# A change to a kernel

A Trainium2 kernel in Tile. Each change is traced through the code before it is run; then its result is given, and at the end why.

## The inputs

From the reference program:

~~~python
D_MODEL = 1024
BATCH = 1
SEQ = 256
DEPTH = 1
CHUNK = 64
Q_BLOCK = 128
MEM_LEN = 256
EPS = 1e-6
DA_HEADS = 4
DA_QK_DIM = D_MODEL // 16
DA_V_DIM = 2 * DA_QK_DIM
DA_QK_COLS = DA_HEADS * 2 * DA_QK_DIM
DA_WIDTH = DA_HEADS * DA_V_DIM
GLA_HEADS = 4
GLA_K_DIM = D_MODEL // 16
GLA_V_DIM = D_MODEL // 8
GLA_QK_COLS = GLA_HEADS * GLA_K_DIM
GLA_WIDTH = GLA_HEADS * GLA_V_DIM
GLA_GATE_RANK = 16
GLA_TAU = 16.0
MIX_WIDTH = DA_WIDTH + GLA_WIDTH
IN_WIDTH = 2 * DA_QK_COLS + DA_WIDTH + 2 * GLA_QK_COLS + 2 * GLA_WIDTH + GLA_GATE_RANK
CROSS_HEADS = 4
CROSS_DIM = D_MODEL // CROSS_HEADS
N_GROUPS = 4
EXPERTS_PER_GROUP = 8
N_EXPERTS = N_GROUPS * EXPERTS_PER_GROUP
TOP_K = 2
D_EXPERT = D_MODEL // 2
EXPERT_BLOCK = 128
HEAD_DIM = 64
MOBA_HEADS = 8
MOBA_BLOCK = 256
MOBA_TOPK = 3
MOBA_Q_CHUNK = 8
DSA_HEADS = 8
DSA_TOPK = 256
DSA_Q_CHUNK = 16
IDX_HEADS = 8
IDX_DIM = 64
X_HEADS = 4
X_HEAD_DIM = 128
ROPE_THETA = 10000.0
RMS_EPS = 1e-6
N_BRANCH = 3
NEG_INF = -jnp.inf
def setup_inputs(seed=0):
    out = dict(first_inputs(seed))
    for name, value in second_inputs(seed + 1).items():
        if name != "x":
            out[name + "_2"] = value
    return out
def setup_inputs(seed=0):
    import zlib
    import numpy as np
    out = dict(_drawn_inputs(seed))
    spreads = {}
    factors = {'da_q_norm': 3.73,
     'lambda_k2': 5.096,
     'da_out_norm': 2.812,
     'gla_gate_b': 3.104,
     'gla_out_norm': 3.799,
     'norm_cross': 8.0,
     'norm_mem': 8.0,
     'cross_q_norm': 8.0,
     'cross_k_norm': 6.621,
     'b_group': 8.0,
     'b_expert': 4.527,
     'g_in_2': 7.54,
     'b_merge_2': 8.0,
     'g_mem_2': 8.0,
     'g_final_2': 2.67}
    for name, (base, spread) in spreads.items():
        noise = np.random.default_rng([zlib.crc32(name.encode()), seed]).standard_normal(out[name].shape)
        drawn = base * np.exp(spread * noise) if base else spread * noise
        out[name] = __import__('jax').numpy.asarray(drawn.astype(out[name].dtype))
    for name, factor in factors.items():
        out[name] = (out[name] * factor).astype(out[name].dtype)
    return out
~~~

## The kernel

This version passes the check below. Parts that the changes do not touch are left out, as marked.

~~~python
from contextlib import ExitStack, nullcontext
import numpy as np
import concourse.bass as bass
import concourse.tile as tile
from concourse import mybir
from concourse._compat import with_exitstack
F32 = mybir.dt.float32
F32R = mybir.dt.float32r
BF = mybir.dt.bfloat16
I32 = mybir.dt.int32
U8 = mybir.dt.uint8
OP = mybir.AluOpType
AF = mybir.ActivationFunctionType
AX = mybir.AxisListType
P = 128
T = 256
D = 1024
PSUM = bass.MemoryType.PSUM
NEG = -1e30
LAM_INIT = 0.8 - 0.6
PRIO = 400
V_MIX, V_CROSS, V_MEM, V_FFN, V_IN2, V_MEM2, V_MERGE = 0, 8, 16, 24, 32, 40, 48
V_DAQ, V_DAK, V_DAO, V_GLAO, V_CQ, V_CK = 72, 73, 74, 75, 76, 78
NVEC = 80
C_ID, C_U, C_IOTA, C_ROW, C_ONE, C_COS, C_SIN, C_CAUS = 0, 128, 256, 320, 321, 449, 577, 705
NCST = 961
M_TRI, M_BLK, M_MSK, M_PAIR = 0, 384, 640, 896
NMX = 898
def shape_constants():
# ... lines 30 to 32 left out
    same = (i[:, None] // 64) == (i[None, :] // 64)
    L = (same & (i[:, None] <= i[None, :])).astype(np.float32)
# ... lines 35 to 58 left out
def tile_layers(ctx: ExitStack, tc: tile.TileContext, A, out, dbg=None, upto=99):
    nc = tc.nc
    V, S, PE, G, SP = nc.vector, nc.scalar, nc.tensor, nc.gpsimd, nc.sync
    R1, R2, R3, UT, K2A, K2B = 5, 6, 1, 8, 26, 31
    REUSE = dict(reuse_waits="tile")
    const = ctx.enter_context(tc.tile_pool(name="const", bufs=1))
    small = ctx.enter_context(tc.tile_pool(name="small", bufs=4))
    ring1 = ctx.enter_context(tc.tile_pool(name="ring1", bufs=1))
    utp = ctx.enter_context(tc.tile_pool(name="utp", bufs=1))
    wspf = ctx.enter_context(tc.tile_pool(name="wspf", bufs=1))
    pmm = ctx.enter_context(tc.tile_pool(name="pmm", bufs=4, space=PSUM))
    psm = ctx.enter_context(tc.tile_pool(name="psm", bufs=4, space=PSUM))
    st = {"ring2": None, "n": 0, "floor": 10 ** 9}
    ORDER = "222222uuuu11111uuu3u"
    def unit(dt=F32):
        if st["ring2"] is None:
            return ring1.tile([P, 2048], dt, tag="w1", name="w1", bufs=R1)
        r = ORDER[st["n"] % len(ORDER)]
        st["n"] += 1
        if r == "u":
            return ut((P, 2048), dt)
        if r == "1":
            return ring1.tile([P, 2048], dt, tag="w1", name="w1", bufs=R1)
        if r == "2":
            return st["ring2"].tile([P, 2048], dt, tag="w2", name="w2", bufs=R2)
        return st["ring3"].tile([P, 2048], dt, tag="w3", name="w3", bufs=R3)
    def mmp(shape=(P, 512)):
        return pmm.tile(list(shape), F32, tag="mm", name="mm")
    def smp(shape=(P, 512)):
        return psm.tile(list(shape), F32, tag="sm", name="sm")
    def tiny(n, dt=F32):
        return small.tile([P, n], dt, tag=f"t{n}", name=f"t{n}", bufs=8 if n < 32 else 3)
    def k2(shape=(P, 512), dt=F32):
        return st["k2"].tile(list(shape), dt, tag="k2", name="k2")
    def ut(shape=(P, 2048), dt=F32, name="ut"):
        return utp.tile(list(shape), dt, tag="ut", name=name, bufs=UT)
    def dump(name, ap):
        if dbg is not None and name in dbg:
            SP.dma_start(dbg[name], ap)
    def open_layer(n, k2n, wn):
        st["wsp"] = tc.alloc_tile_pool(name="wsp" + n, bufs=wn, **REUSE)
        st["k2"] = tc.alloc_tile_pool(name="k2" + n, bufs=k2n, **REUSE)
    def close_layer():
        for k in ("k2", "wsp"):
            st[k].release()
    def w_units(W, c0, n, k0, nd, dmas=1):
        us = []
        for k in range(k0, k0 + nd, 4):
            u = unit()
            v = u[:, :4 * n].rearrange("p (d n) -> p d n", d=4)
            c = 4 // dmas
            for i in range(0, 4, c):
                SP.dma_start(v[:, i:i + c], W[(k + i) * P:(k + i + c) * P, c0:c0 + n].rearrange("(d p) n -> p d n", p=P))
            us.append(v)
        return us
    h = const.tile([P, 2, D], F32, name="h")
    cst = const.tile([P, NCST], F32, name="cst")
# ... lines 116 to 120 left out
        for tt in range(2):
            SP.dma_start(h[:, tt, b * 512:(b + 1) * 512], A["x"][tt * P:(tt + 1) * P, b * 512:(b + 1) * 512])
        us += w_units(A["w_in"], 0, 512, 4 * b, 4, 2)
    mx = tc.alloc_tile_pool(name="mx", bufs=1, **REUSE)
    vec_r = mx.tile([NVEC, P], F32, name="vec_r")
# ... lines 126 to 128 left out
    cstm = mx.tile([P, NMX], F32, name="cstm")
    wgr = mx.tile([P, 128], F32, name="wgr")
    gw = mx.tile([16, 256], F32, name="gw")
    gb = mx.tile([P, 256], F32, name="gb")
    wrt = mx.tile([P, 320], F32, name="wrt")
    brt = const.tile([P, 40], F32, name="brt")
    lamv = mx.tile([P, 4, 64], F32, name="lamv")
    ident = cst[:, C_ID:C_ID + P]
    tri = cstm[:, M_TRI:M_TRI + 384]
    ones = cst[:, C_ONE:C_ONE + P]
    iota = cst[:, C_IOTA:C_IOTA + 32]
    iota1 = cst[:, C_IOTA + 32:C_IOTA + 64]
    U = cst[:, C_U:C_U + P]
    vec = const.tile([P, NVEC], F32, name="vec")
# ... lines 143 to 145 left out
    hb = const.tile([P, 26], F32, name="hb")
# ... lines 147 to 149 left out
    junk_a = const.tile([P, 512], BF, name="junk_a")
    def col(i):
        return vec[:, i:i + 1]
# ... lines 153 to 170 left out
    def rsqrt2(x):
        y, q = tiny(2), tiny(2)
        V.tensor_scalar(y.bitcast(I32), x.bitcast(I32), -0.5, float(0x5f3759df), op0=OP.mult, op1=OP.add)
        for f in (3.0, 12.0, 768.0):
            for c in range(2):
                s = slice(c, c + 1)
                V.scalar_tensor_tensor(q[:, s], y[:, s], y[:, s], x[:, s], op0=OP.mult, op1=OP.mult)
            for c in range(2):
                s = slice(c, c + 1)
                V.scalar_tensor_tensor(y[:, s], q[:, s], f, y[:, s], op0=OP.subtract, op1=OP.mult)
        return y
    def row_ms(src):
        p = tiny(4)
        for b in range(2):
            S.activation(junk_a, src(0, b), AF.Square, scale=1 / 32, accum_out=p[:, 2 * b:2 * b + 1])
            V.scalar_tensor_tensor(junk_a, src(1, b), 1 / 1024, src(1, b), op0=OP.mult, op1=OP.mult,
                                   accum_out=p[:, 2 * b + 1:2 * b + 2])
        return p
    def row_stats(p):
        ss, ev = tiny(2), tiny(2)
        V.scalar_tensor_tensor(ss, p[:, 0:2], 1e-6, p[:, 2:4], op0=OP.add, op1=OP.add)
        G.tensor_scalar(ev, ss, 1e-6, None, op0=OP.mult)
        return rsqrt(ss, 1.0, 2, 0.0), ev
    def rows4(t=None):
        if t is not None:
            return lambda tt, b: t[:, tt, b * 512:(b + 1) * 512]
        ts = [[k2() for _ in range(2)] for _ in range(2)]
        return lambda tt, b: ts[tt][b]
    def load_rows(src):
        r = rows4()
        for tt in range(2):
            for b in range(2):
                SP.dma_start(r(tt, b), src[tt * P:(tt + 1) * P, b * 512:(b + 1) * 512])
        return r
    hss = {}
    def residual(ps, blk):
        for tt in range(2):
            hs = h[:, tt, blk * 512:(blk + 1) * 512]
            V.tensor_tensor(hs, ps[tt], hs, op=OP.add)
        if blk == 0:
            hss["p"] = tiny(4)
        for tt in range(2):
            S.activation(junk_a[:, :512], h[:, tt, blk * 512:(blk + 1) * 512], AF.Square, scale=1 / 32,
                         accum_out=hss["p"][:, 2 * blk + tt:2 * blk + tt + 1])
    def h_rs():
        ss = tiny(2)
        V.scalar_tensor_tensor(ss, hss["p"][:, 0:2], 1e-6, hss["p"][:, 2:4], op0=OP.add, op1=OP.add)
        return rsqrt2(ss)
    def scaled(xn, src, rs):
        for b in range(2):
            V.tensor_scalar(xn(0, b), src(0, b), rs[:, 0:1], None, op0=OP.mult)
            S.activation(xn(1, b), src(1, b), AF.Copy, scale=rs[:, 1:2])
        return xn
    def evac_split(hi, lo, ps, g=None):
        if g is None:
            S.activation(hi, ps, AF.Copy)
            V.tensor_tensor(lo, ps, hi.bitcast(F32), op=OP.subtract)
        else:
            st["ev"] = (S.activation(hi, ps, AF.Copy, scale=g),
                        V.scalar_tensor_tensor(lo, ps, g, hi.bitcast(F32), op0=OP.mult, op1=OP.subtract))
    def ut_pair():
        return ut((P, 8, T), F32R, "uh"), ut((P, 8, T), F32R, "ul")
    def feature_major(xn, v0, pair=None, qs=range(4)):
        uh, ul = pair or ut_pair()
        for q in qs:
            ps = smp((P, 2, T))
            for tt in range(2):
                for dd in range(2):
                    d = 2 * q + dd
                    PE.transpose(ps[:, dd, tt * P:(tt + 1) * P], xn(tt, d // 4)[:, d % 4 * P:(d % 4 + 1) * P], ident)
            for dd in range(2):
                d = 2 * q + dd
                evac_split(uh[:, d], ul[:, d], ps[:, dd], col(v0 + d))
        return uh, ul
    hsrc = rows4(h)
    def w_split(src, fill):
        d, n = src.shape[1:]
        if fill:
            wh = wspf.tile([P, d * n], F32R, tag="whf", name="whf", bufs=2)
            wl = wspf.tile([P, d * n], F32R, tag="wlf", name="wlf", bufs=2)
        else:
            wh = st["wsp"].tile([P, d * n], F32R, tag="whm", name="whm")
            wl = st["wsp"].tile([P, d * n], F32R, tag="wlm", name="wlm")
        wh = wh.rearrange("p (d n) -> p d n", d=d)
        wl = wl.rearrange("p (d n) -> p d n", d=d)
        with tc.high_priority(offset=0 if fill else max(0, min(PRIO, tc.cur_priority - st["floor"]))):
# ... lines 257 to 266 left out
        at = 0
# ... lines 268 to 290 left out
        def __init__(self, uT, W, c0, form):
            self.a, self.form, self.ps, self.k = (uT, W, c0), form, None, 0
            self.us = w_units(W, c0, 512, 0, 8)
        def run(self, n=8):
            n = min(n, 8 - self.k)
            self.ps = gemm(*self.a, 512, self.form, fill=1, ps=self.ps, part=(self.k, n), us=self.us)
            self.k += n
    def gemm_res(uT, W, then=None, halves=(0, 1)):
        ps = [None, None]
        for half in halves:
            for blk in range(2):
                ps[blk] = gemm(uT, W, blk * 512, 512, "A", ps=ps[blk], part=(4 * half, 4),
                               ends=(4 * halves[0], 4 * halves[1] + 3))
        for blk in range(2):
            residual(ps[blk], blk)
            if then:
                then(blk)
    W_IN = A["w_in"]
# ... lines 309 to 318 left out
    msk = mx.tile([P, 256], U8, name="msk")
# ... lines 320 to 326 left out
    grT = mx.tile([16, T], F32, name="grT")
    V.tensor_copy(grT, gps[:16, :T])
    zps = smp((P, 2, 256))
    for tt in range(2):
        PE.matmul(zps[:, tt], grT[:, tt * P:(tt + 1) * P], gw, start=True, stop=True)
    z, az = k2((P, 2, 256)), k2((P, 2, 256))
    for tt in range(2):
        V.scalar_tensor_tensor(z[:, tt], zps[:, tt], rs1[:, tt:tt + 1], gb, op0=OP.mult, op1=OP.add)
    V.scalar_tensor_tensor(az, z, -1.0, z, op0=OP.mult, op1=OP.max)
    S.activation(az, az, AF.Exp, scale=-1.0)
    S.activation(az, az, AF.Ln, bias=1.0)
    la = k2((P, 2, 256))
    V.scalar_tensor_tensor(la, z, 0.0, az, op0=OP.min, op1=OP.subtract)
# ... lines 340 to 344 left out
        V.tensor_scalar(dqT[f], dqps[f], col(V_DAQ), None, op0=OP.mult)
# ... lines 346 to 354 left out
    for tt in range(2):
# ... lines 356 to 361 left out
    V.tensor_scalar(sc_q, rq, 0.125, None, op0=OP.mult)
    V.tensor_scalar(ns_q, rq, -0.125, None, op0=OP.mult)
    Ex = ut((P, 4, 2, T), name="Ex")
    for tt in range(2):
# ... lines 366 to 375 left out
        for tt in range(2):
            V.tensor_tensor(kn_[tt], dkps[tt].rearrange("p (a b) -> p a b", a=8),
                            rk[:, 8 * tt:8 * tt + 8, None].to_broadcast([P, 8, 64]), op=OP.mult)
    Ub, ones_b = const.tile([P, P], BF, name="Ub"), const.tile([P, P], BF, name="ones_b")
# ... lines 380 to 385 left out
    def mem_T():
        mT.extend(feature_major(memx, V_MEM))
        mst.extend(row_stats(row_ms(memx)))
# ... lines 389 to 392 left out
    def mem_gemm(i, n=8):
        if i not in mf:
            mf[i] = Filler(mT, A["w_ckv"], i * 512, "A")
        mf[i].run(n)
    def mem_keys(blk):
        ps = mf[blk].ps
        ss4 = tiny(4)
        mkn[blk] = kn_ = [k2((P, 2, 256)) for _ in range(2)]
        for tt in range(2):
            S.activation(kn_[tt].rearrange("p a b -> p (a b)"), ps[tt], AF.Copy)
        for tt in range(2):
            for hh in range(2):
                S.activation(junk_a[:, :256], kn_[tt][:, hh], AF.Square, accum_out=ss4[:, 2 * tt + hh:2 * tt + hh + 1])
        rk = rsqrt(ss4, 1.0 / 256, 4, mst[1])
        for tt in range(2):
            G.tensor_tensor(kn_[tt], kn_[tt], rk[:, 2 * tt:2 * tt + 2, None].to_broadcast([P, 2, 256]), op=OP.mult)
    def mem_keys_T(blk):
        kn_ = mkn[blk]
        for hh in range(2):
            pt = smp((P, 2, T))
            for tt in range(2):
                for cc in range(2):
                    PE.transpose(pt[:, cc, tt * P:(tt + 1) * P], kn_[tt][:, hh, cc * P:(cc + 1) * P],
                                 ident)
            for cc in range(2):
                S.activation(kT[2 * blk + hh][:, cc], pt[:, cc], AF.Copy, scale=col(V_CK + cc))
    def mem_values(blk):
        ps = mf[2 + blk].ps
        if blk == 0:
            vvs.append(ut((P, 4, 512), name="vv"))
        for tt in range(2):
            S.activation(vvs[0][:, 2 * tt + blk], ps[tt], AF.Copy, scale=mst[0][:, tt:tt + 1])
    dkT = []
    for tt in range(2):
# ... lines 427 to 430 left out
        S.activation(x, ps, AF.Copy, scale=col(V_DAK))
        dkT.append(x)
    R1t = mx.tile([P, T], F32, name="R1t")
    ps = smp((P, 2, P))
    for tt in range(2):
# ... lines 436 to 439 left out
    lt = mx.tile([P, 64], F32, name="lt")
# ... lines 441 to 445 left out
    nlam = const.tile([P, 1], F32, name="nlam")
# ... lines 447 to 485 left out
    def diff_pT(tt):
        pT = []
        for kt in range(tt + 1):
            ps = smp((P, 4, P))
            for hd in range(4):
                PE.transpose(ps[:, hd], smt[tt][hd][0][:, kt * P:(kt + 1) * P], ident)
            p = k2((P, 4, P))
            S.activation(p, ps, AF.Copy)
            pT.append(p)
        pTd.append(pT)
# ... lines 496 to 500 left out
    V.scalar_tensor_tensor(gq, qps[0], 0.125, Rb, op0=OP.mult, op1=OP.mult)
    V.tensor_tensor(gk, qps[1], Rb, op=OP.mult)
    for o, x, e in ((qp, gq, e_pos), (qn, gq, e_neg), (qr, gq, e_run), (kn, gk, e_neg), (kp, gk, e_pos), (kd, gk, e_end)):
        V.tensor_tensor(o, x, e, op=OP.mult)
    gv = [k2() for _ in range(2)]
    vps2 = gemm(u1, W_IN, 2048, 512, "A")
    for tt in range(2):
        S.activation(gv[tt], vps2[tt], AF.Copy, scale=rs1[:, tt:tt + 1])
    diff_scores(1)
    aT = [k2((P, 4, P)) for _ in range(2)]
    for tt in range(2):
# ... lines 512 to 514 left out
        for hp in range(2):
            for w, (kk, qq) in enumerate(((kn, qp), (kp, qn))):
                for r in range(2):
                    rs_ = slice(64 * r, 64 * r + 64)
                    PE.matmul(pss[r][:, w, hp], kk[rs_, hp, tsl], qq[rs_, hp, tsl], start=True, stop=True)
        for r in range(2):
            for w in range(2):
                V.copy_predicated(aT[tt][:, r::2], msk[:, None, w * P:(w + 1) * P].to_broadcast([P, 2, P]), pss[r][:, w])
    kdT = k2((P, 2, 2, P))
    for tt in range(2):
        ps = smp((P, 2, P))
        for f in range(2):
            PE.transpose(ps[:, f], kd[:, f, tt * P:(tt + 1) * P], ident)
        S.activation(kdT[:, tt], ps, AF.Copy)
    mem_T()
    dv = [k2() for _ in range(2)]
    dps = gemm(u1, W_IN, 1024, 512, "A")
    for tt in range(2):
        S.activation(dv[tt], dps[tt], AF.Copy, scale=rs1[:, tt:tt + 1])
    diff_pT(0)
    state = [None]
    for c in range(3):
        rs_ = slice(64 * (c % 2), 64 * (c % 2) + 64)
        ps = smp((P, 2, P))
        for hp in range(2):
            for r in range(2):
                PE.matmul(ps[64 * r:64 * r + 64, hp], kdT[rs_, c // 2, hp, 64 * r:64 * r + 64],
                          gv[c // 2][rs_, (2 * hp + r) * P:(2 * hp + r + 1) * P], start=True, stop=True)
        s = k2((P, 2, P))
        if c == 0:
# ... lines 545 to 554 left out
    for tt in range(2):
        o = k2((P, 4, P))
        pss = [smp((P, 2, P)) for _ in range(2)]
        for hp in range(2):
            for r in range(2):
                hd = 2 * hp + r
                PE.matmul(pss[r][:, hp], aT[tt][:, hd], gv[tt][:, hd * P:(hd + 1) * P], start=True, stop=True)
            for cc in range(2):
                c = 2 * tt + cc
                for r in range(2) if c else ():
                    rs_ = slice(64 * r, 64 * r + 64)
                    PE.matmul(pss[r][64 * cc:64 * cc + 64, hp], qr[rs_, hp, c * 64:c * 64 + 64], state[c][rs_, hp],
                              start=False, stop=True, skip_group_check=True)
        for r in range(2):
            V.tensor_copy(o[:, r::2], pss[r])
# ... lines 570 to 583 left out
    for tt in range(2):
# ... lines 585 to 588 left out
        for hd in range(4):
            S.activation(junk_a[:, :P], ps[:, hd], AF.Square, scale=r8s[tt][:, hd, 0:1],
                         accum_out=ss4[:, 4 * tt + hd:4 * tt + hd + 1])
        dps4.append(ps)
    gt = []
    for tt in range(2):
        t = k2()
        S.activation(t, gps2[tt], AF.Tanh, scale=hr1[:, tt:tt + 1])
        V.scalar_tensor_tensor(t, t, 1.0, gps2[tt], op0=OP.add, op1=OP.mult)
        gt.append(t)
    for tt in range(2):
# ... lines 600 to 606 left out
    for tt in range(2):
# ... lines 608 to 615 left out
    def cat(b, src, g, tt):
        ps = smp((P, 4, P))
        for hd in range(4):
            PE.transpose(ps[:, hd], src[:, hd], ident)
        sl = (slice(None), slice(4 * b, 4 * b + 4), slice(tt * P, (tt + 1) * P))
        evac_split(ch[sl], cl[sl], ps, g)
    ch, cl = ut_pair()
    for tt in range(2):
        cat(1, og[tt], hb[:, 25:26], tt)
    for tt in range(2):
        cat(0, da[tt], hb[:, 24:25], tt)
    uc = []
    def uc_half(b):
        uc[:] = feature_major(hsrc, V_CROSS, uc or None, range(2 * b, 2 * b + 2))
    gemm_res((ch, cl), A["w_o"], uc_half, (1, 0))
    dump("h1", h)
# ... lines 632 to 651 left out
    for hd in range(4):
        for tt in range(2):
            PE.matmul(rq_ps[:, tt, hd:hd + 1], sq[hd][:, tt * P:(tt + 1) * P], ones[:, :1], start=True, stop=True)
    rq = rsqrt(rq_ps.rearrange("p a b -> p (a b)"), 1.0 / 256, 8, evc)
    sc_q, ns_q = tiny(8), tiny(8)
# ... lines 657 to 662 left out
    for hp in range(2):
        for tt in range(2):
# ... lines 665 to 673 left out
            for hh in range(2):
                j = 2 * hp + hh
                S.activation(e[:, hh], ps[:, hh], AF.Exp, bias=nb[:, hh:hh + 1],
                             scale=sc_q[:, 4 * tt + j:4 * tt + j + 1], accum_out=s2[:, hh:hh + 1])
            V.reciprocal(r2, s2)
            for hh in range(2):
# ... lines 680 to 684 left out
    for hd in range(4):
        ps = smp((P, 2, T))
        for tt in range(2):
            for mt in range(2):
                PE.transpose(ps[:, mt, tt * P:(tt + 1) * P], pt_in[hd][tt][:, mt * P:(mt + 1) * P], ident)
        p = wspf.tile([P, 2, T], F32, tag="whf", name="p", bufs=2)
        S.activation(p, ps, AF.Copy)
        ps = smp((P, 2, T))
        for dc in range(2):
# ... lines 694 to 699 left out
    lps = []
    def by_chunk(t):
        v = t.rearrange("p t (b f k) -> p t b k f", b=2, k=4)
        return lambda tt, d: v[:, tt, d // 4, d % 4]
    def rows_T(xfT, x, b):
        for q in range(2 * b, 2 * b + 2):
            ps = smp((P, 2, T))
            for tt in range(2):
                for dd in range(2):
                    d = 2 * q + dd
                    PE.transpose(ps[:, dd, tt * P:(tt + 1) * P], x(tt, d), ident)
            S.activation(xfT[:, 2 * q], ps[:, 0], AF.Copy, scale=col(V_FFN + 2 * q))
            V.tensor_scalar(xfT[:, 2 * q + 1], ps[:, 1], col(V_FFN + 2 * q + 1), None, op0=OP.mult)
    def logits(b):
        rows_T(xfT, by_chunk(h), b)
        if b == 0:
            lps.append(smp((P, 2, 40)))
        for d in range(4 * b, 4 * b + 4):
            for tt in range(2):
                PE.matmul(lps[0][:, tt], xfT[:, d, tt * P:(tt + 1) * P], wrt[:, d * 40:(d + 1) * 40], start=d + tt == 0,
                          stop=d == 7, skip_group_check=True)
    gemm_res((oh, ol), A["w_co"], logits)
    dump("h2", h)
    close_layer()
    mx.release()
    if upto <= 2:
        return
    moeb = tc.alloc_tile_pool(name="moeb", bufs=1, **REUSE)
    st["ring3"] = tc.alloc_tile_pool(name="ring3", bufs=1, **REUSE)
    st["ring2"] = tc.alloc_tile_pool(name="ring2", bufs=1, **REUSE)
    def mt(shape, name, dt=F32):
        return moeb.tile([P] + list(shape), dt, name=name)
    def bc(ap, n):
        return ap[:, :, None].to_broadcast([P, 2, n])
    xnt = mt([2, D], "xn")
    rs = row_stats(hss["p"])[0]
    for b in range(2):
        for tt in range(2):
            S.activation(rows4(xnt)(tt, b), hsrc(tt, b), AF.Copy, scale=rs[:, tt:tt + 1])
    xn = by_chunk(xnt)
    lg = mt([2, 40], "lg")
    for tt in range(2):
        V.scalar_tensor_tensor(lg[:, tt], lps[0][:, tt], rs[:, tt:tt + 1], brt, op0=OP.mult, op1=OP.add)
    vals, vale = mt([2, 8], "vals"), mt([2, 8], "vale")
    G.memset(vals, 3e38)
    G.memset(vale, 3e38)
    pen, mle, ml2 = mt([2, 8], "pen"), mt([2, 32], "mle"), mt([2, 32], "ml2")
    V.tensor_reduce(vals[:, :, 0:1], lg[:, :, :4], axis=AX.X, op=OP.max)
    for tt in range(2):
        V.match_replace(pen[:, tt], vals[:, tt], lg[:, tt, :8], 1e37)
    V.tensor_scalar(pen, pen, 1e36, NEG, op0=OP.is_lt, op1=OP.mult)
    V.tensor_tensor(mle.rearrange("p a (g e) -> p a g e", g=4), lg[:, :, 8:].rearrange("p a (g e) -> p a g e", g=4),
                    pen[:, :, :4, None].to_broadcast([P, 2, 4, 8]), op=OP.add)
    top = mt([2, 8], "top")
    for tt in range(2):
        V.max(top[:, tt], mle[:, tt])
    V.tensor_copy(vale[:, :, :2], top[:, :, :2])
    for tt in range(2):
        V.match_replace(ml2[:, tt], vale[:, tt], mle[:, tt], 1e37)
    M = mt([2, 32], "M", BF)
    V.tensor_scalar(M, ml2, 1e36, None, op0=OP.is_gt)
    pps = smp((P, 2, 32))
    PE.matmul(pps[:, 0], Ub, M[:, 0], start=True, stop=True)
    PE.matmul(pps[:, 1], ones_b, M[:, 0], start=True, stop=False)
    PE.matmul(pps[:, 1], Ub, M[:, 1], start=False, stop=True)
    pos, over = mt([2, 32], "pos"), mt([2, 32], "over")
    V.scalar_tensor_tensor(pos, pps, 1.0, M, op0=OP.add, op1=OP.mult)
    sel = {}
    def gather(q, half):
        if half == 0:
            Dm = moeb.tile([P, 2, 4, 32], F32, tag="Dm", name="Dm", bufs=2)
            for tt in range(2):
                V.tensor_tensor(Dm[:, tt], iota1[:, None, :].to_broadcast([P, 4, 32]),
                                pos[:, tt, 4 * q:4 * q + 4, None].to_broadcast([P, 4, 32]), op=OP.is_equal)
            sel[q] = (Dm, moeb.tile([P, 8, P], F32, tag="xg", name="xg", bufs=2))
        Dm, xg = sel[q]
        ps = smp((P, 4, P))
        for dd in range(4):
            for tt in range(2):
                PE.matmul(ps[:, dd], xn(tt, 4 * half + dd), Dm[:, tt].rearrange("p e s -> p (e s)"),
                          start=tt == 0, stop=tt == 1)
        for dd in range(4):
            d = 4 * half + dd
            if dd % 2:
                S.activation(xg[:, d], ps[:, dd], AF.Copy, scale=col(V_FFN + d))
            else:
                V.tensor_scalar(xg[:, d], ps[:, dd], col(V_FFN + d), None, op0=OP.mult)
    gather(0, 0)
    eg, se, pg = mt([2, 4], "eg"), mt([2], "se"), mt([2], "pg")
    V.tensor_tensor(eg, lg[:, :, :4], vals[:, :, 0:1].to_broadcast([P, 2, 4]), op=OP.subtract)
    S.activation(eg, eg, AF.Exp)
    V.tensor_reduce(se, eg, axis=AX.X, op=OP.add)
    gate, den = mt([2, 32], "gate"), mt([2], "den")
    V.tensor_tensor(gate, mle, vale[:, :, 0:1].to_broadcast([P, 2, 32]), op=OP.subtract)
    S.activation(gate, gate, AF.Exp)
    V.tensor_tensor(gate, gate, M, op=OP.mult)
    V.tensor_reduce(den, gate, axis=AX.X, op=OP.add)
    V.tensor_tensor(den, den, se, op=OP.mult)
    V.reciprocal(pg, den)
    V.tensor_tensor(gate, gate, bc(pg, 32), op=OP.mult)
    V.tensor_scalar(over, pos, 32.5, None, op0=OP.is_gt)
    V.tensor_tensor(over, over, gate, op=OP.mult)
    cps = smp((P, 64))
    for tt in range(2):
        PE.matmul(cps[:32, 0:1], M[:, tt], ones_b[:, :1], start=tt == 0, stop=tt == 1)
    flag = moeb.tile([32, 1], F32, name="flag")
    V.tensor_scalar(flag, cps[:32, 0:1], 32.5, None, op0=OP.is_gt)
    cps = smp((P, 64))
    PE.matmul(cps[:32, 0:1], U[:32, :32], flag, start=True, stop=True)
    ohr = moeb.tile([32, 32], F32, name="ohr")
    V.tensor_scalar(ohr, iota[:32], cps[:32, 0:1], flag, op0=OP.is_equal, op1=OP.mult)
    cps = smp((P, 64))
    PE.matmul(cps[:1, :32], cst[:32, C_ROW:C_ROW + 1], ohr, start=True, stop=True)
    PE.matmul(cps[:1, 32:33], flag, ones[:32, :1], start=True, stop=True)
    lst = moeb.tile([1, 33], I32, name="lst")
    V.tensor_copy(lst, cps[:1, :33])
    loads, loaded = [], []
    def chained():
        return tc.issue_after(st["dma"].ins) if 0 < len(loaded) < len(ORDER) else nullcontext()
    def add_gu(q, k):
        def go(g, j):
            u = unit().rearrange("p (d n) -> p d n", d=4)
            with chained():
                st["dma"] = SP.dma_start(u, A[g][4 * q + j, 4 * k * P:(4 * k + 4) * P, :].rearrange("(p d) n -> p d n", p=P))
            return [u]
        loads.extend([lambda g=g, j=j: go(g, j) for g in ("w_e_gate", "w_e_up") for j in range(4)])
    def add_dn(q, k, fine):
        W = A["w_e_down"]
        def go(j):
            u = unit().rearrange("p (c n) -> p c n", c=2)
            with chained():
                st["dma"] = SP.dma_start(u, W[4 * q + j, 2 * k * P:2 * (k + 1) * P, :].rearrange("(p c) n -> p c n", p=P))
            return [u]
        def go_fine():
            us = [unit().rearrange("p (c n) -> p c n", c=2) for _ in range(4)]
            for cc in range(2):
                for b in range(2):
                    for j in range(4):
                        SP.dma_start(us[j][:, cc, b * 512:(b + 1) * 512],
                                     W[4 * q + j, 2 * k * P:2 * (k + 1) * P, b * 512:(b + 1) * 512]
                                     .rearrange("(p c) n -> p c n", p=P)[:, cc])
            return us
        loads.extend([go_fine] if fine else [lambda j=j: go(j) for j in range(4)])
    for q in range(8):
        for k in range(2):
            add_gu(q, k)
        for k in range(2):
            add_dn(q, k, fine=q == 7 and k == 1)
    def fetch(n):
        while len(loaded) < n:
            loaded.extend(loads.pop(0)())
    def weights(n):
        st["i"] += n
        fetch(st["i"])
        return loaded[st["i"] - n:st["i"]]
    st["i"] = 0
    fetch(len(ORDER))
    def silu_mul(o, gp, up, t):
        S.activation(t, gp, AF.Tanh, scale=0.5)
        V.scalar_tensor_tensor(t, t, 1.0, gp, op0=OP.add, op1=OP.mult)
        V.scalar_tensor_tensor(o, t, 0.5, up, op0=OP.mult, op1=OP.mult)
    def experts(q):
        Dm, xg = sel[q]
        gp, up = mmp(), mmp()
        for k in range(2):
            for g, ps in enumerate((gp, up)):
                us = weights(4)
                for dd in range(4):
                    d = 4 * k + dd
                    for j in range(4):
                        PE.matmul(ps[32 * j:32 * j + 32], xg[:, d, 32 * j:32 * j + 32], us[j][:, dd],
                                  start=d == 0, stop=d == 7, tile_position=(0, 32 * j))
                if q == 0 and k == g == 0:
                    gather(0, 1)
            if q < 7:
                gather(q + 1, k)
        t = wspf.tile([P, 512], F32, tag="whf", name="mt", bufs=2)
        silu_mul(t, gp, up, t)
        t4 = t.rearrange("p (k f c) -> p k c f", k=2, c=2)
        ps = smp((P, 4, P))
        for c in range(4):
            PE.transpose(ps[:, c], t4[:, c // 2, c % 2], ident)
        hT = moeb.tile([P, 4, P], F32, tag="hT", name="hT", bufs=1)
        S.activation(hT, ps, AF.Copy)
        V.tensor_tensor(Dm, Dm, gate[:, :, 4 * q:4 * q + 4, None].to_broadcast([P, 2, 4, 32]), op=OP.mult)
        ps = smp((P, 2, P))
        for tt in range(2):
            PE.transpose(ps[:, tt], Dm[:, tt].rearrange("p e s -> p (e s)"), ident)
        DT = moeb.tile([P, 2, P], F32, tag="DT", name="DT", bufs=1)
        V.tensor_copy(DT, ps)
        dn = [mmp(), mmp()]
        for k in range(2):
            us = weights(4)
            for cc in range(2):
                c = 2 * k + cc
                for b in range(2):
                    for j in range(4):
                        PE.matmul(dn[b][32 * j:32 * j + 32], hT[:, c, 32 * j:32 * j + 32],
                                  us[j][:, cc, b * 512:(b + 1) * 512], start=c == 0, stop=c == 3, tile_position=(0, 32 * j))
        o = [wspf.tile([P, 512], F32, tag="wlf", name="eo", bufs=2) for _ in range(2)]
        S.activation(o[0], dn[0], AF.Copy)
        S.activation(o[1][:, :256], dn[1][:, :256], AF.Copy)
        V.tensor_copy(o[1][:, 256:], dn[1][:, 256:])
        for b in range(2):
            ps = []
            for tt in range(2):
                ps.append(smp())
                PE.matmul(ps[tt], DT[:, tt], o[b], start=True, stop=True)
            if q == 7:
                residual(ps, b)
                u2r[:] = feature_major(hsrc, V_IN2, u2r or None, range(2 * b, 2 * b + 2))
            else:
                for tt in range(2):
                    hs = h[:, tt, b * 512:(b + 1) * 512]
                    V.tensor_tensor(hs, ps[tt], hs, op=OP.add)
    def overflow():
        xfT = ut((P, 8, T), name="xfo")
        ow = moeb.tile([P, 2, 512], F32, tag="xg", name="ow", bufs=2)
        hd_ = [wspf.tile([P, 2, T], F32, tag="wlf", name="eo", bufs=2) for _ in range(2)]
        for t in [xfT, ow] + hd_:
            G.memset(t[:, 0, :1], 0.0)
        n_over = nc.values_load(lst[0:1, 32:33], min_val=0, max_val=15)
        with tc.For_i(0, n_over, 1) as i:
            e = nc.values_load(lst[0:1, bass.ds(i, 1)], min_val=0, max_val=31)
            for b in range(2):
                rows_T(xfT, xn, b)
            gc = mt([2], "gc")
            V.tensor_copy(gc, over[:, :, bass.ds(e, 1)].rearrange("p a b -> p (a b)"))
            pss = [[mmp((P, 2, T)) for _ in range(2)] for _ in range(2)]
            for g, W in enumerate((A["w_e_gate"], A["w_e_up"])):
                for k in range(4):
                    SP.dma_start(ow, W[bass.ds(e, 1), (k // 2) * 512:(k // 2) * 512 + 512, :]
                                 .rearrange("o (p d) n -> p (o d) n", p=P)[:, k % 2 * 2:k % 2 * 2 + 2])
                    for dd in range(2):
                        d = 2 * k + dd
                        for c in range(4):
                            PE.matmul(pss[g][c // 2][:, c % 2], ow[:, dd, c * P:(c + 1) * P], xfT[:, d],
                                      start=d == 0 and c % 2 == 0, stop=d == 7, skip_group_check=True)
            for f in range(2):
                silu_mul(hd_[f], pss[0][f], pss[1][f], hd_[f])
            dn = [[mmp() for _ in range(2)] for _ in range(2)]
            for c in range(4):
                SP.dma_start(ow, A["w_e_down"][bass.ds(e, 1), c * P:(c + 1) * P, :].rearrange("o p (b n) -> p (o b) n", b=2))
                for tt in range(2):
                    for b in range(2):
                        PE.matmul(dn[tt][b], hd_[c // 2][:, c % 2, tt * P:(tt + 1) * P], ow[:, b], start=c == 0, stop=c == 3)
            for tt in range(2):
                for b in range(2):
                    hs = h[:, tt, b * 512:(b + 1) * 512]
                    V.scalar_tensor_tensor(hs, dn[tt][b], gc[:, tt:tt + 1], hs, op0=OP.mult, op1=OP.add)
    m2 = {}
    def mem2_in():
        t = ut((P, 2, D))
        for tt in range(2):
            SP.dma_start(t[:, tt], A["mem_2"][tt * P:(tt + 1) * P])
        m2["x"] = rows4(t)
    def mem2_T():
        m2["T"] = feature_major(scaled(m2["x"], m2["x"], row_stats(row_ms(m2["x"]))[0]), V_MEM2)
    xkv = []
    def mem2_k():
        xkv.append(ut((P, 4, 512), name="xkv"))
        ps = gemm(m2["T"], A["w_mem_kv_2"], 0, 512, "B", fill=1)
        for f in range(2):
            S.activation(xkv[0][:, f], ps[f].rearrange("p a b -> p (a b)"), AF.Copy)
    def mem2_v():
        ps = gemm(m2["T"], A["w_mem_kv_2"], 512, 512, "A", fill=1)
        for tt in range(2):
            S.activation(xkv[0][:, 2 + tt], ps[tt], AF.Copy)
    u2r = []
    for q in range(8):
        experts(q)
        if 1 < q < 6:
            (mem2_in, mem2_T, mem2_k, mem2_v)[q - 2]()
        if q == 0:
            fetch(st["i"] + 12)
            overflow()
    dump("h3", h)
    xkT = [xkv[0][:, f].rearrange("p (a b) -> p a b", a=2) for f in range(2)]
    xv = [xkv[0][:, 2 + tt] for tt in range(2)]
    st["ring2"].release()
    st["ring3"].release()
    st["ring2"] = None
    moeb.release()
    if upto <= 3:
        return
    open_layer("b", K2B, 2)
    W2 = A["w_in_2"]
    rs2 = row_stats(hss["p"])[0]
    u2 = feature_major(scaled(rows4(), hsrc, rs2), V_IN2)
    trig = k2((P, 2, 2, 64))
    for tt in range(2):
        V.tensor_scalar(trig[:, 0, tt], cst[:, C_COS + 64 * tt:C_COS + 64 * tt + 64], rs2[:, tt:tt + 1], None, op0=OP.mult)
        V.tensor_scalar(trig[:, 1, tt], cst[:, C_SIN + 64 * tt:C_SIN + 64 * tt + 64], rs2[:, tt:tt + 1], None, op0=OP.mult)
    def rope(o, ps, tt, late=False):
        n = ps.shape[1]
        cos = trig[:, 0, tt] if late else cst[:, C_COS + 64 * tt:C_COS + 64 * tt + 64]
        sin = trig[:, 1, tt] if late else cst[:, C_SIN + 64 * tt:C_SIN + 64 * tt + 64]
        cos, sin = (t[:, None, :].to_broadcast([P, n, 64]) for t in (cos, sin))
        a, b = k2((P, n, 64)), k2((P, n, 64))
        V.tensor_tensor(a, ps, cos, op=OP.mult)
        V.tensor_tensor(b, ps, sin, op=OP.mult)
        V.tensor_tensor(o[:, :, :32], a[:, :, :32], b[:, :, 32:], op=OP.add)
        V.tensor_tensor(o[:, :, 32:], a[:, :, 32:], b[:, :, :32], op=OP.add)
    def heads(ps):
        return ps.rearrange("p (a b) -> p a b", b=64)
    def roped_T(c0):
        ps = gemm(u2, W2, c0, 512, "A")
        r = []
        for tt in range(2):
            o = k2((P, 8, 64))
            rope(o, heads(ps[tt]), tt)
            r.append(pairs_T(o))
        return r
    def pairs_T(o):
        pt = smp((P, 4, P))
        for p in range(4):
            PE.transpose(pt[:, p], o[:, 2 * p:2 * p + 2].rearrange("p a b -> p (a b)"), ident)
        x = k2((P, 4, P))
        S.activation(x, pt, AF.Copy)
        return x
    ps0 = gemm(u2r, W2, 4096, 320, "A")
# ... lines 1021 to 1023 left out
    for tt in range(2):
        o, ik2 = k2((P, 8, 64)), k2((P, 2, 64))
        rope(o[:, :5], heads(ps0[tt][:, :320]), tt, True)
        rope(o[:, 5:8], heads(ps1[tt][:, :192]), tt, True)
        rope(ik2[:, :1], heads(ps1[tt][:, 192:256]), tt, True)
        V.tensor_copy(ik2[:, 1], ik2[:, 0])
        w = tiny(8)
# ... lines 1031 to 1038 left out
    for tt in range(2):
        nk = (tt + 1) * P
        acc = accs[tt]
        for p0 in range(0, 4, 4 // (tt + 1)):
            n = 4 // (tt + 1)
            pss = [smp((P, n, nk)) for _ in range(2)]
            for p in range(n):
                for r in range(2):
                    rs_ = slice(64 * r, 64 * r + 64)
                    PE.matmul(pss[r][:, p], iqT[tt][rs_, p0 + p], ikT[rs_, :nk], start=True, stop=True)
            for r in range(2):
                rl = k2((P, n, nk))
                S.activation(rl, pss[r], AF.Relu)
                for p in range(n):
# ... lines 1053 to 1055 left out
                    else:
                        V.scalar_tensor_tensor(acc, rl[:, p], wq[tt][:, g:g + 1], acc, op0=OP.mult, op1=OP.add)
        V.tensor_tensor(acc, acc, cst[:, C_CAUS + 256 - nk:C_CAUS + 256], op=OP.add)
    def top64(tt, n):
        for _ in range(n):
            t8 = tiny(8)
            V.max(t8, accs[tt])
            V.match_replace(accs[tt], t8, accs[tt], -3e38)
    def top_mask(tt):
        nk = (tt + 1) * P
        V.tensor_scalar(dmask[tt], accs[tt], -2e38, NEG, op0=OP.is_ge, op1=OP.mult)
        V.tensor_tensor(dmask[tt], dmask[tt], cst[:, C_CAUS + 256 - nk:C_CAUS + 256], op=OP.min)
    def gate_T(c0):
        ps = gemm(u2, W2, c0, 512, "B")
        r = []
        for f in range(2):
            t = k2((P, 2, T))
            S.activation(t, ps[f], AF.Tanh, scale=0.5)
            V.scalar_tensor_tensor(t, t, 1.0, ps[f], op0=OP.add, op1=OP.mult)
            r.append(t)
        return r
    def split4(ps2, sg):
        yh = [k2((P, 2, T), F32R) for _ in range(2)]
        yl = [k2((P, 2, T), F32R) for _ in range(2)]
        for f in range(2):
            y = k2((P, 2, T))
            V.scalar_tensor_tensor(y, ps2[f], 0.5, sg[f], op0=OP.mult, op1=OP.mult)
            S.activation(yh[f], y, AF.Copy)
            V.tensor_tensor(yl[f], y, yh[f].bitcast(F32), op=OP.subtract)
        return yh, yl
    class Chunks:
        def __init__(self, ts):
            self.ts = ts
        def __getitem__(self, ix):
            p, d = ix[0], ix[1]
            return self.ts[d // 2][(p, d % 2) + tuple(ix[2:])]
    def attend(qT, kT, v, masks):
        pT = [[None] * 2 for _ in range(2)]
        for tt in range(2):
# ... lines 1095 to 1098 left out
            for p0 in range(0, 4, n):
                pss = [smp((P, n, nk)) for _ in range(2)]
                for p in range(n):
                    for kt in range(tt + 1):
                        for r in range(2):
                            rs_ = slice(64 * r, 64 * r + 64)
                            PE.matmul(pss[r][:, p, kt * P:(kt + 1) * P], qT[tt][rs_, p0 + p], kT[kt][rs_, p0 + p],
                                      start=True, stop=True)
                for r in range(2):
                    x = k2((P, n, nk))
                    for p in range(n):
                        hd = 2 * (p0 + p) + r
                        V.tensor_tensor_reduce(x[:, p], pss[r][:, p], masks[tt], 1.0, -3e38, OP.add, OP.max, m8[:, hd:hd + 1])
                        V.tensor_scalar(nb[:, hd:hd + 1], m8[:, hd:hd + 1], -0.125, None, op0=OP.mult)
                        S.activation(x[:, p], x[:, p], AF.Exp, bias=nb[:, hd:hd + 1], scale=0.125,
                                     accum_out=s8[:, hd:hd + 1])
                        V.reciprocal(r8[:, hd:hd + 1], s8[:, hd:hd + 1])
                        V.tensor_scalar(x[:, p], x[:, p], r8[:, hd:hd + 1], None, op0=OP.mult)
                        e[hd] = x[:, p]
            for kt in range(tt + 1):
                pT[tt][kt] = []
                for hh in range(2):
# ... lines 1121 to 1123 left out
                    x = k2((P, 4, P))
                    S.activation(x, pt, AF.Copy)
                    pT[tt][kt].append(x)
        ys = []
# ... lines 1128 to 1139 left out
    def plain(c0):
        ps = gemm(u2, W2, c0, 512, "A")
        r = []
        for tt in range(2):
            x = k2()
            S.activation(x, ps[tt], AF.Copy)
            r.append(x)
        return r
    uacc = ut((P, 8, T), name="uacc")
    def branch(i, y, W, blk, first):
        gp = gemm(u2, W2, 5704 + i * D + blk * 512, 512, "B")
        tg = []
        for f in range(2):
            t = k2((P, 2, T))
            for cc in range(2):
                S.activation(t[:, cc], gp[f][:, cc], AF.Tanh, scale=0.5,
                             bias=hb[:, 8 * i + 4 * blk + 2 * f + cc:8 * i + 4 * blk + 2 * f + cc + 1])
            tg.append(t)
# ... lines 1158 to 1171 left out
    top64(1, 2)
    caus = [cst[:, C_CAUS + 128:C_CAUS + 256], cst[:, C_CAUS:C_CAUS + 256]]
    ym = split4(attend(mqT, mkT, mv, caus), mg)
    dqT = roped_T(2048)
# ... lines 1176 to 1178 left out
    for tt in range(2):
# ... lines 1180 to 1185 left out
    for f in range(2):
        S.activation(xqT[f], ps[f], AF.Copy)
    xgt = gate_T(5192)
    e = [[None] * 2 for _ in range(4)]
    isc = float(128.0 ** -0.5)
    for tt in range(2):
        m4, s4, nb, r4 = tiny(4), tiny(4), tiny(4), tiny(4)
        for f in range(2):
            ps = smp((P, 2, T))
            for hh in range(2):
                PE.matmul(ps[:, hh], xqT[f][:, hh, tt * P:(tt + 1) * P], xkT[f][:, hh], start=True, stop=True)
            c2 = slice(2 * f, 2 * f + 2)
            V.tensor_reduce(m4[:, c2], ps, axis=AX.X, op=OP.max)
            V.tensor_scalar(nb[:, c2], m4[:, c2], -isc, None, op0=OP.mult)
            x = k2((P, 2, T))
            for hh in range(2):
                j = 2 * f + hh
                S.activation(x[:, hh], ps[:, hh], AF.Exp, bias=nb[:, j:j + 1], scale=isc, accum_out=s4[:, j:j + 1])
            V.reciprocal(r4[:, c2], s4[:, c2])
            for hh in range(2):
# ... lines 1206 to 1209 left out
    for hd in range(4):
        ps = smp((P, 2, T))
        for tt in range(2):
            for m in range(2):
                PE.transpose(ps[:, m, tt * P:(tt + 1) * P], e[hd][tt][:, m * P:(m + 1) * P], ident)
        p = k2((P, 2, T))
        S.activation(p, ps, AF.Copy)
        if hd % 2 == 0:
            ys.append(smp((P, 2, T)))
# ... lines 1219 to 1235 left out
    S.dma_start(gfin, bass.AP(tensor=A["g_final"].tensor, offset=A["g_final"].offset, ap=[[0, P], [1, D]]))
    hg = [k2() for _ in range(2)]
    for tt in range(2):
        V.tensor_tensor(hg[tt], h[:, tt, :512], gfin[:, :512], op=OP.mult)
    rs = h_rs()
    V.tensor_scalar(rs, rs, -1.0 / 8192, None, op0=OP.mult)
    for tt in range(2):
        S.activation(hg[tt], hg[tt], AF.Copy, scale=rs[:, tt:tt + 1])
# ... lines 1244 to 1272 left out
_INS = ("x", "mem", "mem_2", "vecs", "cst", "cstm", "lam", "gw", "gb", "w_gr", "w_rt", "b_rt", "g_final",
        "w_in", "w_o", "w_cq", "w_ckv", "w_co", "w_e_gate", "w_e_up", "w_e_down", "w_in_2", "w_mem_kv_2",
        "w_up_moba_2", "w_up_dsa_2", "w_up_cross_2", "w_out_2")
def kernel(**inputs):
    import concourse.bacc as bacc
    from concourse.bass_utils import run_bass_kernel_spmd
    arrays = pack(inputs)
    nc = bacc.Bacc("TRN2", target_bir_lowering=False, num_devices=1)
    A = {k: nc.dram_tensor(k, arrays[k].shape, mybir.dt.from_np(arrays[k].dtype), kind="ExternalInput").ap()
         for k in _INS}
    out = nc.dram_tensor("out", (T, D), F32, kind="ExternalOutput").ap()
    with tile.TileContext(nc) as tc:
        tile_layers(tc, A, out)
    r = run_bass_kernel_spmd(nc, [{k: arrays[k] for k in _INS}], core_ids=[0])
    return r.results[0]["out"].reshape(1, T, D)
~~~

## The check

Each version is built for the chip and then run in the instruction-level simulator with its race detector on. The run must end, and the outputs must be finite and agree with the reference within bounds. A version can fail by a data race, a semaphore race, a deadlock, NaN or inf, wrong values, a read of memory that it has not written, or a refusal by the build. The simulator fills memory that was never written with NaN and refuses most reads of bytes that still belong to an earlier tile. Tile gives a tile its slot at its first write; tiles of one tag take their slots in the order in which the code first writes them, while other ready work may be reordered; a deadlock over slots is found when the kernel is built.

## Change 1, to the kernel above

~~~diff
--- before.py
+++ after.py
@@ -735,8 +735,10 @@
     rs = row_stats(hss["p"])[0]
     for b in range(2):
         for tt in range(2):
-            S.activation(rows4(xnt)(tt, b), hsrc(tt, b), AF.Copy, scale=rs[:, tt:tt + 1])
-    xn = by_chunk(xnt)
+            S.activation(xnt[:, tt, b * 512:(b + 1) * 512].rearrange("p (k f) -> p k f", k=4),
+                         hsrc(tt, b).rearrange("p (f k) -> p k f", k=4), AF.Copy, scale=rs[:, tt:tt + 1])
+    def xn(tt, d):
+        return xnt[:, tt, d * P:(d + 1) * P]
     lg = mt([2, 40], "lg")
     for tt in range(2):
         V.scalar_tensor_tensor(lg[:, tt], lps[0][:, tt], rs[:, tt:tt + 1], brt, op0=OP.mult, op1=OP.add)
@@ -799,20 +801,6 @@
     V.tensor_tensor(gate, gate, bc(pg, 32), op=OP.mult)
     V.tensor_scalar(over, pos, 32.5, None, op0=OP.is_gt)
     V.tensor_tensor(over, over, gate, op=OP.mult)
-    cps = smp((P, 64))
-    for tt in range(2):
-        PE.matmul(cps[:32, 0:1], M[:, tt], ones_b[:, :1], start=tt == 0, stop=tt == 1)
-    flag = moeb.tile([32, 1], F32, name="flag")
-    V.tensor_scalar(flag, cps[:32, 0:1], 32.5, None, op0=OP.is_gt)
-    cps = smp((P, 64))
-    PE.matmul(cps[:32, 0:1], U[:32, :32], flag, start=True, stop=True)
-    ohr = moeb.tile([32, 32], F32, name="ohr")
-    V.tensor_scalar(ohr, iota[:32], cps[:32, 0:1], flag, op0=OP.is_equal, op1=OP.mult)
-    cps = smp((P, 64))
-    PE.matmul(cps[:1, :32], cst[:32, C_ROW:C_ROW + 1], ohr, start=True, stop=True)
-    PE.matmul(cps[:1, 32:33], flag, ones[:32, :1], start=True, stop=True)
-    lst = moeb.tile([1, 33], I32, name="lst")
-    V.tensor_copy(lst, cps[:1, :33])
     loads, loaded = [], []
     def chained():
         return tc.issue_after(st["dma"].ins) if 0 < len(loaded) < len(ORDER) else nullcontext()
@@ -873,6 +861,8 @@
                     gather(0, 1)
             if q < 7:
                 gather(q + 1, k)
+            if q == k == 0:
+                sel["crowded"] = crowded()
         t = wspf.tile([P, 512], F32, tag="whf", name="mt", bufs=2)
         silu_mul(t, gp, up, t)
         t4 = t.rearrange("p (k f c) -> p k c f", k=2, c=2)
@@ -912,7 +902,23 @@
                 for tt in range(2):
                     hs = h[:, tt, b * 512:(b + 1) * 512]
                     V.tensor_tensor(hs, ps[tt], hs, op=OP.add)
-    def overflow():
+    def crowded():
+        cps = smp((P, 64))
+        for tt in range(2):
+            PE.matmul(cps[:32, 0:1], M[:, tt], ones_b[:, :1], start=tt == 0, stop=tt == 1)
+        flag = moeb.tile([32, 1], F32, name="flag")
+        V.tensor_scalar(flag, cps[:32, 0:1], 32.5, None, op0=OP.is_gt)
+        cps = smp((P, 64))
+        PE.matmul(cps[:32, 0:1], U[:32, :32], flag, start=True, stop=True)
+        ohr = moeb.tile([32, 32], F32, name="ohr")
+        V.tensor_scalar(ohr, iota[:32], cps[:32, 0:1], flag, op0=OP.is_equal, op1=OP.mult)
+        cps = smp((P, 64))
+        PE.matmul(cps[:1, :32], cst[:32, C_ROW:C_ROW + 1], ohr, start=True, stop=True)
+        PE.matmul(cps[:1, 32:33], flag, ones[:32, :1], start=True, stop=True)
+        lst = moeb.tile([1, 33], I32, name="lst")
+        V.tensor_copy(lst, cps[:1, :33])
+        return lst
+    def overflow(lst):
         xfT = ut((P, 8, T), name="xfo")
         ow = moeb.tile([P, 2, 512], F32, tag="xg", name="ow", bufs=2)
         hd_ = [wspf.tile([P, 2, T], F32, tag="wlf", name="eo", bufs=2) for _ in range(2)]
@@ -971,8 +977,8 @@
         if 1 < q < 6:
             (mem2_in, mem2_T, mem2_k, mem2_v)[q - 2]()
         if q == 0:
-            fetch(st["i"] + 12)
-            overflow()
+            fetch(st["i"] + len(ORDER))
+            overflow(sel["crowded"])
     dump("h3", h)
     xkT = [xkv[0][:, f].rearrange("p (a b) -> p a b", a=2) for f in range(2)]
     xv = [xkv[0][:, 2 + tt] for tt in range(2)]
~~~

### Trace

1. The diff, hunk by hunk.
 - Hunk 1: the four ScalarE copies from `h` to `xnt` write a permuted layout. `xn(tt, d)` becomes a contiguous 128-column slice.
 - Hunk 2: the block making `flag`, `ohr` and `lst` leaves its place. It holds three `smp` tiles (tag `sm`, 4 banks) and `moeb` tiles.
 - Hunk 3: `sel["crowded"] = crowded()` runs in `experts(0)` at k = 0, after `gather(1, 0)`.
 - Hunk 4: that block becomes `crowded()`, which returns `lst`. `overflow` takes `lst` as an argument.
 - Hunk 5: `fetch(st["i"] + 12)` becomes `fetch(st["i"] + len(ORDER))`. This touches tags `w1`, `w2`, `w3` and `ut` ahead of `overflow`.

2. Does the new `xnt` layout give the same chunks? Formerly `by_chunk` read column b*512 + 4f + k for d = 4b + k. Now the source `hsrc(tt, b).rearrange("p (f k) -> p k f", k=4)` has element (k, f) at b*512 + 4f + k. The destination places it at b*512 + 128k + f.
 - For d = 0 the slice 0:128 holds columns 0, 4, ..., 508.
 - For d = 5 (b = 1, k = 1) the slice 640:768 holds 512 + 4f + 1.
 - For d = 7 the slice 896:1024 holds 512 + 4f + 3.
 All three match the old values. Both operands have shape [P, 4, 128], lie in SBUF, are fp32, and step one row in dim 0, so ScalarE may take them.

3. Who else uses `xn` or `xnt`? `gather` calls `xn(tt, 4 * half + dd)`, and `overflow` calls `rows_T(xfT, xn, b)`, which calls `x(tt, d)`. Both use the two-argument form. The four copies write all 2 x 1024 columns before these reads. `logits` still uses `by_chunk(h)`. The `w_rt` ordering is therefore untouched, and this hunk closes.

4. Are names and producers in place for `crowded`? `def crowded()` is executed before the loop `for q in range(8)`, so the closure exists when `experts(0)` calls it. `M`, `ones_b`, `U`, `iota`, `cst` and `ones` are live. `iota` is a slice of `cst`, which is in `const`. The key "crowded" in `sel` does not collide with integer q. `overflow(sel["crowded"])` comes after `experts(0)`, and `V.tensor_copy(lst, cps[:1, :33])` writes all 33 words, which are later read at 32:33 and at i. No read of unwritten data results.

5. Could the moved PSUM tiles block one another? The `sm` tag has 4 slots. Before `crowded`, `lps[0]` is finished by `lg`, `pps` by `pos`, and the gathers by their evacuations.
 - The first `cps` is read by the `flag` comparison, the second by `ohr`, the third by `lst`. Each reader is emitted next and needs only earlier results.
 - The two `start=True` matmuls of the third tile use disjoint columns, and neither accumulates later. The Trainium skill's PSUM page says `first_mm` clears bits and not data, so the 32 columns written first survive.
 - VectorE reads PSUM one tensor at a time here: `iota[:32]` is the tensor, and `cps[:32, 0:1]` and `flag` are scalars, unchanged from before.
 This closes.

6. How many loads are outstanding at the changed `fetch`? `loads` per q: `add_gu` for two k gives 16, and `add_dn` for two k gives 8, so 24. The initial `fetch(len(ORDER))` makes loads 0..19. `experts(0)` calls `weights(4)` four times and then twice more, so `st["i"]` ends at 24 and loads 20..23 are made. Before the change the next call reached 36. Now it reaches 44, so loads 24..43 are created ahead of `overflow()`.

7. Which slot does each load take? `ORDER = "222222uuuu11111uuu3u"`, 20 characters, and `st["n"]` counts one per load from 0, since `ring2` is set just before. Index to tag:
 - 0-5: `w2` (6 slots)
 - 6-9: `ut`
 - 10-14: `w1` (5 slots)
 - 15-17: `ut`
 - 18: `w3` (1 slot)
 - 19: `ut`
 The `ut` letters number 4 + 3 + 1 = 8, which equals `UT` = 8.

8. Do the `w` tags close?
 - `w2`: loads 0-5, then 20-25, then 40-43. Loads 40-43 follow 20-23, which are the last `weights(4)` of `experts(0)` and are read there.
 - `w1`: 30-34 follow 10-14, all below 24.
 - `w3`: 38 follows 18.
 Every one waits only for matmuls of `experts(0)`. No trouble there.

9. What about `ut`? Round one: loads 6, 7, 8, 9, 15, 16, 17, 19, all consumed in `experts(0)`. Round two: loads 26, 27, 28, 29, 35, 36, 37, 39. The old `fetch` to 36 made 26, 27, 28, 29 and 35 only, five tiles, so `xfT = ut((P, 8, T), name="xfo")` was the sixth and could follow load 16. The new `fetch` to 44 makes all eight. `xfT` is then the ninth `ut` tile since the round began, and has to follow one of loads 26..39.

10. Who frees those? `experts(1)` takes loads 24..47 through `weights(4)`. Load 26 is q = 1, k = 0, gate, j = 2, and its only readers are the matmuls `PE.matmul(ps[32 * j:32 * j + 32], xg..., us[j][:, dd], ...)` in `experts(1)`. The other seven (27, 28, 29, 35, 36, 37, 39) are also below 48 and have not been read either. The driver runs `experts(0)`, then `fetch`, then `overflow`, and only then `experts(1)`.

11. Could those matmuls run before `xfT` gets its slot? The first write of `xfT` is `G.memset(t[:, 0, :1], 0.0)`, which stands ahead of `with tc.For_i(0, n_over, 1)`, and the loop body writes the tile through `rows_T`. The `experts(1)` matmuls come after that loop in the code. The loop is real control flow with barriers across engines, not unrolled text, so ready work after it cannot be moved in front of it. Whether `n_over` is 0 at run time is irrelevant, because memset and body are both built.

12. Could `xfT` take a slot ahead of the loads? Tiles of one tag are first written in code order, and the DMAs for 35, 36, 37 and 39 are emitted before the memset, so they hold the slots. Nor is a ninth slot available, since `bufs=UT` is 8. The cycle: the `xfT` memset waits for load 26's release; that release waits for `experts(1)`; `experts(1)` waits for the loop; the loop needs `xfT`.

13. Other tiles in `overflow`: `ow` is the third `xg` tile and follows `sel[0]`'s, read in `experts(0)`. The two `hd_` tiles follow the two `o` tiles of `experts(0)`, which its last matmuls read. Neither adds a wait on later code.

14. Weighing: the layout change and the moved `lst` block hold up. The deeper prefetch fills all eight `ut` slots with weights needed only after the overflow loop, while the loop itself needs one. That is independent of timing and met when slots are assigned at build. Lines left out (`gemm`, `rsqrt`) do not bear on it. The forecast is a deadlock over slots on tag `ut`.

Verdict before the run: it deadlocks (chance of passing: 3 in 100).

### Result

The version deadlocked.

~~~text
DeadlockException: Deadlock detected!
Tile Dm_3333 (needed by I-3334, InstTensorTensor from kernel.py::774) is waiting for a slot of tag 'Dm' (without tag= or offset=, a tile's tag is its name) of pool 'moeb' (bufs=2); all of that tag's slots are held by Dm_2731, Dm_3145.
Tile xfo_2923 (needed by I-2927, InstMemset from kernel.py::926) is waiting for a slot of tag 'ut' of pool 'utp' (bufs=8); all of that tag's slots are held by ut_2887, ut_2889, ut_2891, ut_2893, ut_2905, ut_2907, ut_2909, ut_2913.
Tile w2_3242 (needed by I-3243, InstDMACopy from kernel.py::819) is waiting for a slot of tag 'w2' (without tag= or offset=, a tile's tag is its name) of pool 'ring2' (bufs=6); all of that tag's slots are held by w2_2883, w2_2885, w2_2915, w2_2917, w2_2919, w2_2921.
Tile w1_3289 (needed by I-3290, InstDMACopy from kernel.py::811) is waiting for a slot of tag 'w1' (without tag= or offset=, a tile's tag is its name) of pool 'ring1' (bufs=5); all of that tag's slots are held by w1_2895, w1_2897, w1_2899, w1_2901, w1_2903.
Tile w3_3354 (needed by I-3355, InstDMACopy from kernel.py::811) is waiting for a slot of tag 'w3' (without tag= or offset=, a tile's tag is its name) of pool 'ring3' (bufs=1); all of that tag's slots are held by w3_2911.
If the tiles on a line above must be live at the same time, raise bufs= for their tag or give some of them another tag.
  line 1290, in kernel: with tile.TileContext(nc) as tc:
~~~

## Trying a fix

Step 9 found this: `xfo_2923` is the ninth `ut` tile, and `ut_2887` to `ut_2913` are loads 26-29, 35-37 and 39. The fetch must stop after load 38, its fifteenth, leaving one slot; the `w1`, `w2`, `w3` and `Dm` lines name later code.

~~~diff
--- before.py
+++ after.py
@@ -978,5 +978,5 @@
             (mem2_in, mem2_T, mem2_k, mem2_v)[q - 2]()
         if q == 0:
-            fetch(st["i"] + len(ORDER))
+            fetch(st["i"] + 15)
             overflow(sel["crowded"])
     dump("h3", h)
~~~

Loads 24 to 38 take seven `ut` tiles, so `xfo` is the eighth and waits only for a load read in `experts(0)`. Load 38 takes the single `w3` slot after load 18, also read there. Load 39 is now made in `experts(1)`, where earlier `ut` tiles are freed. The prefetch stays three loads deeper than 12. The remaining risk is a value or race fault in the moved block or layout, which the deadlock could have hidden; it looks small. Chance of passing: 90 in 100.

The patched version passed the check.

The pass confirms that seven `ut` loads leave a slot for `xfT`; the patched version was not run on a chip. The patch cures the fault for the check. It gives up loads 39 to 43 ahead of `overflow`; a second `fetch` after that call could make them before `experts(1)`. "must stop after load 38" is too strict, since stopping earlier, as at 36, also leaves a slot. No run tested the other hunks alone.

## Why change 1 failed

The rule that decides it comes from the check's description: tiles of one tag get their slots at first writes, in code order. The readers of the `ut` weights stand after `overflow`. By the same rule the `mm` order keeps them there: all eight weights are read by matmuls into `gp, up = mmp(), mmp()` of `experts(1)`, which come behind the loop's eight `mmp` tiles, whose matmuls read or depend on `xfT`.

Before the change, `+ 12` put only five `ut` loads ahead of `xfT`.

On a chip. The build stops while the instructions are being ordered, so no program exists and nothing reaches a chip.

The trace in hindsight. Steps 9, 10 and 12 decided it: eight `ut` weight tiles, then `xfT`, then their readers. The message confirms that count.

Step 11 is false in "ready work after it cannot be moved in front of it". `Dm_3145` is the q = 2 tile, made in `experts(1)` after the loop, yet it already holds a slot while the memset I-2927 is still waiting. Step 12 is too broad for the same reason in "`experts(1)` waits for the loop": its matmuls into `gp` and `up` wait, but that `Dm` write did not. The trace did not examine the `mm` order.

The patched version keeps the permuted `xnt` and the moved `crowded` block, so its pass agrees with steps 2 to 5. No second fault showed.

To carry over. When a prefetch is deepened ahead of a block that takes a tile from the same tag, map each load to its tag and count those whose readers come after the block. Where something holds those readers behind the block, the loads must leave that tile a slot; trace what holds them through the tiles that they read and write.
